# A change to a kernel

A Trainium2 kernel in raw Bass. Each change is traced through the code before it is run; then its result is given, and at the end why.

## The inputs

From the reference program:

~~~python
D_MODEL = 1024
BATCH = 1
SEQ = 512
DEPTH = 2
HEAD_DIM = 64
H_A = D_MODEL // HEAD_DIM
KV_A = 4
G_A = H_A // KV_A
WINDOW_A = 128
BLOCK_A = 128
H_B = D_MODEL // HEAD_DIM
DILATED_GROUPS = ((128, 1), (512, 4), (2048, 16))
N_GROUPS_B = len(DILATED_GROUPS)
BLOCK_B = 64
D_FF = -(-8 * D_MODEL // (3 * 256)) * 256
RMS_EPS = 1e-6
NEG = -1e30
CTX_LEN = 256
GRID_W = 64
F_GROUPS = 4
F_GROUP_DIM = D_MODEL // 16
F_WIDTH = F_GROUPS * F_GROUP_DIM
G_HEADS = 4
G_HEAD_DIM = D_MODEL // 16
G_WIDTH = G_HEADS * G_HEAD_DIM
CHUNK = 128
A_HEADS = 8
A_NOPE = D_MODEL // 16
A_ROPE = D_MODEL // 32
A_V = D_MODEL // 16
A_QK = A_NOPE + A_ROPE
A_WIDTH = A_HEADS * A_V
Q_LORA = D_MODEL // 4
KV_LORA = D_MODEL // 8
MIX_WIDTH = F_WIDTH + G_WIDTH + A_WIDTH
IN_WIDTH = 2 * F_WIDTH + 3 * G_WIDTH + Q_LORA + KV_LORA + A_ROPE + A_WIDTH
ROPE_BASE = 10000.0
EPS = 1e-6
Q_BLOCK = 128
_drawn_inputs = setup_inputs
def setup_inputs(seed=0):
    out = dict(first_inputs(seed))
    for name, value in second_inputs(seed + 1).items():
        if name != "x":
            out[name + "_2"] = value
    return out
def setup_inputs(seed=0):
    import zlib
    import numpy as np
    out = dict(_drawn_inputs(seed))
    spreads = {}
    factors = {'norm_mix': 4.547,
     'sink_a': 4.811,
     'norm_final': 2.728,
     'ctx_2': 8.0,
     'c_ctx_2': 3.093,
     'b_mod_2': 5.935,
     'norm_g_2': 7.586,
     'g_ln_g_2': 8.0,
     'g_bs_2': 8.0,
     'q_a_g_2': 8.0,
     'w_uq_2': 3.103,
     'kv_a_g_2': 8.0,
     'q_norm_g_2': 8.0,
     'k_norm_g_2': 8.0}
    for name, (base, spread) in spreads.items():
        noise = np.random.default_rng([zlib.crc32(name.encode()), seed]).standard_normal(out[name].shape)
        drawn = base * np.exp(spread * noise) if base else spread * noise
        out[name] = __import__('jax').numpy.asarray(drawn.astype(out[name].dtype))
    for name, factor in factors.items():
        out[name] = (out[name] * factor).astype(out[name].dtype)
    return out
~~~

## The kernel

This version passes the check below. Parts that the changes do not touch are left out, as marked.

~~~python
import numpy as np
from concourse import bass, mybir
from concourse.alu_op_type import AluOpType as ALU
F32 = mybir.dt.float32
F32R = mybir.dt.float32r
ACT = mybir.ActivationFunctionType
AX = mybir.AxisListType
P = 128
D_MODEL = 1024
KT = D_MODEL // P
SEQ = 512
TT = SEQ // P
CTX = 256
# ... lines 14 to 16 left out
HD = 64
D_FF = 2816
FT = D_FF // P
WIN = 128
DIL = 4
MT = 3 * KT
A_HEADS, A_NOPE, A_ROPE, A_V = 8, 64, 32, 64
A_QK = A_NOPE + A_ROPE
BIG = 1e32
RING = 4
LEAD = 3
MROWS = 5
def stream_plan():
# ... lines 30 to 38 stand in the diff
    s += [("down", 0, j) for j in range(FT)]
    for p in range(8):
        for g in range(3):
            s += [("bq", g, p), ("bk", g, p), ("bv", g, p), ("mod", *mod.pop(0))]
    s += [("ob", t) for t in range(KT)]
# ... lines 44 to 56 left out
def natural(ap):
# ... lines 58 to 62 left out
class Core:
    def __init__(self, nc, io, V_):
        self.nc, self.io, self.V_ = nc, io, V_
        self.T, self.V, self.A, self.G, self.S = nc.tensor, nc.vector, nc.scalar, nc.gpsimd, nc.sync
        sb = self.sb
        self.ps = nc.alloc_psum_tensor("ps", [P, 8, 512], F32)
        off = (nc.sbuf_base + 31) // 32 * 32
        self.w_lo = nc.alloc_sbuf_tensor("w_lo", [P, RING, 1024], F32R)
# ... lines 71 to 74 left out
        self.ident = sb("ident", [P, P])
# ... lines 76 to 79 left out
        self.modraw = [sb(f"modraw{l}", [P, MT * 4]) for l in range(2)]
        self.modv = sb("modv", [P, 2, MT, 2])
        self.amul = sb("amul", [P, 2, KT, 2])
        self.r_tok = sb("r_tok", [P, 3, NT])
        self.RB1 = sb("RB1", [P, SEQ])
        self.RB = sb("RB", [P, ALLT])
# ... lines 86 to 89 left out
        self.w_low = nc.alloc_semaphore("w_low")
        self.w_used = nc.alloc_semaphore("w_used")
        self.d_const = nc.alloc_semaphore("d_const")
        self.d_x = [nc.alloc_semaphore(f"d_x{i}") for i in range(4)]
        self.d_y = nc.alloc_semaphore("d_y")
        self.d_out = nc.alloc_semaphore("d_out")
        self.ones_set = nc.alloc_semaphore("ones_set")
        self.c_high = nc.alloc_semaphore("c_high")
        self.c_low = nc.alloc_semaphore("c_low")
# ... lines 99 to 102 left out
        self.inverted = Count(nc, "inverted")
# ... lines 104 to 109 left out
    def ctx(self, name, shape, dt=F32):
        size = int(np.prod(shape[1:])) * 4
        t = self.nc.alloc_sbuf_tensor_at(name, shape, dt, offset=self.offset)
        self.offset += (size + 31) // 32 * 32
        return t
    def vcol(self, name, i=0):
        return self.vec[:, self.V_[name] + i * KT:self.V_[name] + (i + 1) * KT]
    def flat(self, bank, start, n):
        return self.ps[:, :, :].rearrange("p b n -> p (b n)")[:, bank * 512 + start:bank * 512 + start + n]
    def split_high(self, n):
        if n < NB:
# ... lines 121 to 135 stand in the diff
    def feat_chunk(self, n, out, h, ks):
        wh, wl = self.weights(n, KT)
        for k in ks:
            ins = self.mm3(out, wh[:, k, :], wl[:, k, :], h[0][:, k, :], h[1][:, k, :], k == 0, k == KT - 1)
        return ins
    def mod_chunk(self, n, out, ks):
        wh, wl = self.weights(n, KT)
        for k in ks:
            self.T.matmul(out[:, 0:4], wh[:, k, :], self.c4[:, k, :], start=k == 0, stop=False)
            ins = self.T.matmul(out[:, 0:2], wl[:, k, :], self.c4[:, k, 0:2], start=False, stop=k == KT - 1)
        return ins
    def sum_rows(self, bank, src, start, stop):
        return self.T.matmul(self.flat(bank, 0, src.shape[-1]), self.ones[:, :], src, start=start, stop=stop)
class Count:
    def __init__(self, nc, name):
        self.h = nc.alloc_semaphore(name)
# ... lines 152 to 156 left out
def sync_stream(c):
    S, w = c.S, c.io["wstream"]
    for n in range(NB):
        if n >= RING:
            S.wait_ge(c.w_used, n + 1 - RING)
# ... lines 162 to 168 left out
class Begin:
# ... lines 170 to 184 left out
    def tensor(self):
        c = self.c
        T = c.T
        T.wait_ge(c.ones_set, 1)
        T.wait_ge(c.d_const, 48)
        for k in range(2 * KT):
            T.wait_ge(c.squared.h, self.sq0 + k + 1)
            src = c.sq[:, k % 2, 0:SEQ] if k < KT else c.sq[:, k % 2, 0:CTX]
            c.sum_rows(0 if k < KT else 2, src, k % KT == 0, k % KT == KT - 1).then_inc(c.summed.h, 1)
        T.wait_ge(c.c_low, 1)
        T.wait_ge(c.h_low.h, self.hl0 + KT)
        T.wait_ge(c.rooted.h, self.st0 + 2)
    def vector(self):
        c, h = self.c, self.h
        V, gain = c.V, c.vcol("norm_mix", 0)
# ... lines 200 to 215 left out
        A, gain, cv = c.A, c.vcol("norm_mix", 0), c.V_["c"]
# ... lines 217 to 241 left out
        self.c, self.n0, self.nb, self.act, self.order = c, n0, nb, act, order
        self.h, self.gain, self.norder = h, gain, norder
        self.banks, self.late_at = banks, late_at
# ... lines 245 to 254 left out
        c, (ah, al) = self.c, self.act
        T = c.T
# ... lines 257 to 298 left out
        V = c.V
# ... lines 300 to 331 left out
        A = c.A
# ... lines 333 to 360 left out
        V, RB1, r12 = c.V, c.RB1[:, :], c.RB[:, 0:SEQ]
# ... lines 362 to 370 left out
        A, r12 = c.A, c.RB[:, 0:SEQ]
# ... lines 372 to 376 left out
        V, RB1 = c.V, c.RB1[:, :]
# ... lines 378 to 383 left out
class Units:
# ... lines 385 to 387 left out
        sem = lambda what: c.nc.alloc_semaphore(name + what)
        self.scored, self.turned, self.summed_v, self.out_turned = sem("scored"), sem("turned"), sem("summed_v"), sem("out_turned")
        self.biased, self.out_normed, self.out_low = sem("biased"), sem("out_normed"), sem("out_low")
        self.exped, self.copied, self.out_high = sem("exped"), sem("copied"), sem("out_high")
        self.sink_in, self.sink_exped = sem("sink_in"), sem("sink_exped")
        self.evacuated, self.mod_out, self.bias_made = sem("evacuated"), sem("mod_out"), sem("bias_made")
        self.v_made, self.v_turned, self.d_tables = sem("v_made"), sem("v_turned"), sem("d_tables")
        self.prob = [c.ctx(name + f"prob{i}", [P, width]) for i in range(2)]
        self.probT = [c.ctx(name + f"probT{i}", [P, width]) for i in range(2)]
        self.nm = [c.ctx(name + f"nm{i}", [P, 8]) for i in range(2)]
        self.den = [c.ctx(name + f"den{i}", [P, 8]) for i in range(2)]
        self.tmp8 = c.ctx(name + "tmp8", [P, 8])
        self.osb = c.ctx(name + "osb", [P, 512])
    def score(self, u, pieces):
        T = self.c.T
        if u >= self.nbuf:
            T.wait_ge(self.biased, u - self.nbuf + 1)
        for start, width, q, k in pieces:
            ins = T.matmul(self.c.flat(self.s_bank + u % self.nbuf, start, width), q, k, start=True, stop=True)
        ins.then_inc(self.scored, 1)
    def bias_and_max(self, u, n, bias):
        c = self.c
        c.V.wait_ge(self.scored, u + 1)
        if u >= 2:
            c.V.wait_ge(self.turned, u - 1)
        c.V.tensor_tensor_reduce(self.prob[u % 2][:, 0:n], c.flat(self.s_bank + u % self.nbuf, 0, n), bias,
                                 -(HD ** -0.5), 3e38, ALU.add, ALU.min,
                                 self.nm[u // 8 % 2][:, u % 8:u % 8 + 1]).then_inc(self.biased, 1)
    def exp(self, u, n):
        A, par, s = self.c.A, u // 8 % 2, u % 8
        A.wait_ge(self.biased, u + 1)
        A.activation(self.prob[u % 2][:, 0:n], self.prob[u % 2][:, 0:n], ACT.Exp, bias=self.nm[par][:, s:s + 1],
                     scale=-1.0, accum_out=self.den[par][:, s:s + 1]).then_inc(self.exped, 1)
    def turn_probs(self, u, n):
        c = self.c
        c.T.wait_ge(self.exped, u + 1)
        if u >= self.nbuf:
            c.T.wait_ge(self.copied, u - self.nbuf + 1)
        for k in range(n // P):
            ins = c.T.transpose(c.flat(self.t_bank + u % self.nbuf, k * P, P), self.prob[u % 2][:, k * P:(k + 1) * P],
                                c.ident[:, :])
        ins.then_inc(self.turned, 1)
    def copy_probs(self, u, n):
        c = self.c
        c.A.wait_ge(self.turned, u + 1)
        if u >= 2:
            c.A.wait_ge(self.summed_v, u - 1)
        c.A.activation(self.probT[u % 2][:, 0:n], c.flat(self.t_bank + u % self.nbuf, 0, n),
                       ACT.Copy).then_inc(self.copied, 1)
    def values(self, u, vs, col):
        c = self.c
        c.T.wait_ge(self.copied, u + 1)
        if u % 8 == 0 and u:
            c.T.wait_ge(self.out_normed, u // 8)
        for k, v in enumerate(vs):
            ins = c.T.matmul(c.flat(self.o_bank, col, HD), self.probT[u % 2][:, k * P:(k + 1) * P], v,
                             start=k == 0, stop=k == len(vs) - 1)
        ins.then_inc(self.summed_v, 1)
    def norm_out(self, tile, sink, spread):
        c, par = self.c, tile % 2
        V = c.V
# ... lines 449 to 459 left out
        V.tensor_tensor(self.osb[:, :].rearrange("p (u d) -> p u d", u=8),
                        c.flat(self.o_bank, 0, 512).rearrange("p (u d) -> p u d", u=8),
                        spread(self.den[par][:, :]), ALU.mult).then_inc(self.out_normed, 1)
    def exp_sinks(self, tile):
        c = self.c
        c.A.wait_ge(self.sink_in, tile + 1)
        c.A.activation(self.tmp8[:, :], self.tmp8[:, :], ACT.Exp).then_inc(self.sink_exped, 1)
    def turn_out(self, tile):
        c = self.c
        c.T.wait_ge(self.out_normed, tile + 1)
        if tile:
            c.T.wait_ge(self.out_low, tile)
        for b in range(4):
            ins = c.T.transpose(c.flat(self.ot_bank, b * P, P), self.osb[:, b * P:(b + 1) * P], c.ident[:, :])
        ins.then_inc(self.out_turned, 1)
    def write_high(self, tile, dst):
        c = self.c
        c.A.wait_ge(self.out_turned, tile + 1)
        c.A.activation(dst[:, tile * 512:(tile + 1) * 512], c.flat(self.ot_bank, 0, 512),
                       ACT.Copy).then_inc(self.out_high, 1)
    def write_low(self, tile, dst, hi):
        c = self.c
        c.V.wait_ge(self.out_high, tile + 1)
        cols = slice(tile * 512, (tile + 1) * 512)
        c.V.tensor_tensor(dst[:, cols], c.flat(self.ot_bank, 0, 512), hi[:, cols].bitcast(F32),
                          ALU.subtract).then_inc(self.out_low, 1)
    def turn_values(self, vT, bank, count):
        c = self.c
        c.T.wait_ge(self.v_made, count)
        for t in range(TT):
# ... lines 490 to 639 stand in the diff
        self.c, self.n0, self.h, self.ah, self.al, self.x_done = c, n0, h, ah, al, x_done
        self.dist = c.ctx("dist1", [P, DIL * self.NK])
        self.bias = [c.ctx(f"bias1_{i}", [P, self.NK]) for i in range(2)]
        self.qT = [[c.ctx(f"dqT{i}{g}", [P, SEQ]) for g in range(3)] for i in range(2)]
        self.kT = [[c.ctx(f"dkT{i}{g}", [P, SEQ]) for g in range(3)] for i in range(2)]
        self.vS = [[c.ctx(f"dvS{i}{g}", [P, DIL, P]) for g in range(3)] for i in range(2)]
        self.at = Units(c, "da_", 1, self.NK, 64)
        self.vT = c.ctx("dvT", [P, SEQ])
        self.pb = (6, 7)
    def project(self, j, s):
        c, at, n = self.c, self.at, self.n0 + 12 * j + s
        T, bank = c.T, self.pb[s % 2]
        T.wait_ge(c.w_low, n + 1)
        i = 12 * j + s - 2
        if i >= 0 and i % 4 == 3:
            T.wait_ge(at.mod_out, i // 4 + 1)
        elif i >= 0:
            T.wait_ge(at.evacuated, i // 4 * 3 + i % 4 + 1)
        if s % 4 == 3:
            c.mod_chunk(n, c.ps[:, bank, :], range(KT)).then_inc(c.w_used, 1)
            at.turn_values(self.vT, self.pb[(s - 1) % 2], j * 3 + s // 4 + 1)
        else:
            c.feat_chunk(n, c.ps[:, bank, :], self.h, range(KT)).then_inc(c.w_used, 1)
    def attend(self, tile, s):
        at, par, base = self.at, tile % 2, tile * 8
        q, k, v = self.qT[par], self.kT[par], self.vS[par]
        if s == 0:
            self.c.T.wait_ge(at.evacuated, tile * 9 + 9)
        if s < 8:
            e, r = s // 4, s % 4
            rows, own = slice(HD * e, HD * e + HD), slice(r * P, (r + 1) * P)
# ... lines 671 to 675 left out
        if 2 <= s <= 9:
            e, r = (s - 2) // 4, (s - 2) % 4
            cols = slice(HD * e, HD * e + HD)
# ... lines 679 to 682 left out
    def tensor(self):
        for j in range(9):
            for s in range(12):
                if j < 8:
                    self.project(j, s)
                if j:
                    self.attend(j - 1, s)
    def vector(self):
        c, at = self.c, self.at
        V = c.V
        for j in range(9):
            tile, par = j - 1, j % 2
            for s in range(12):
                g, what = s // 4, s % 4
# ... lines 697 to 700 left out
                elif j < 8:
                    V.wait_ge(c.w_used, self.n0 + j * 12 + s + 1)
                    src = c.ps[:, self.pb[s % 2], :]
                    if what == 2:
                        V.tensor_tensor(self.vT[:, :], src, c.RB[:, 0:SEQ], ALU.mult).then_inc(at.v_made, 1)
                    else:
                        dst = (self.qT, self.kT)[what][par][g]
# ... lines 708 to 716 left out
    def make_bias(self, tile, s):
        c, at, u = self.c, self.at, tile * 8 + s
        if u >= 2:
            c.A.wait_ge(at.biased, u - 1)
        c.A.activation(self.bias[s % 2][:, :], self.dist[:, s % 4 * self.NK:(s % 4 + 1) * self.NK], ACT.Copy,
                       scale=c.slope[:, 16 + tile * 2 + s // 4:17 + tile * 2 + s // 4]).then_inc(at.bias_made, 1)
    def scalar(self):
        c, at = self.c, self.at
        A = c.A
# ... lines 726 to 756 left out
        self.c, self.n0, self.h, self.mod = c, n0, h, mod
# ... lines 758 to 761 left out
        sem = lambda what: c.nc.alloc_semaphore(name + what)
# ... lines 763 to 775 left out
        T = c.T
# ... lines 777 to 804 left out
        V, rb = c.V, c.RB[:, 0:SEQ]
# ... lines 806 to 821 left out
        A = c.A
# ... lines 823 to 847 left out
    def last(self):
        self.c.T.wait_ge(self.m_low, FT)
def vector_modulation(c, rows_out):
    V, vec, V_ = c.V, c.vec, c.V_
# ... lines 852 to 869 left out
ROWS = (("cq", 0), ("cq", 1), ("ckv", 0), ("gg", 0), ("gg", 1), ("gu", 0), ("gu", 1), ("fg", 0), ("fg", 1),
        ("ag", 0), ("ag", 1), ("ag", 2), ("ag", 3))
class Layer:
    def __init__(self, c, l, n0, sems, final):
        self.c, self.l, self.n0, self.final, self.e = c, l, n0, final, sems
# ... lines 875 to 880 left out
        L = f"l{l}_"
# ... lines 882 to 901 left out
        after = c.offset
# ... lines 903 to 913 left out
        at = lambda name, shape, off, dt=F32: nc.alloc_sbuf_tensor_at(L + name, shape, dt, offset=off)
# ... lines 915 to 923 left out
        self.kT = c.ctx(L + "kT", [A_QK, A_HEADS, ALLT])
        self.qT = c.ctx(L + "qT", [A_QK, A_HEADS, ALLT])
        self.vS = c.ctx(L + "vS", [P, NT, A_HEADS * A_V])
        stage2 = c.offset
        sem = lambda what: nc.alloc_semaphore(L + what)
# ... lines 929 to 972 left out
        A = c.A
        for sem, some in ((self.d_s2, self.loads2), (self.d_s1, self.loads)):
# ... lines 975 to 984 left out
        V = c.V
# ... lines 986 to 1004 left out
        for lo, n, cond, _ in self.parts:
# ... lines 1006 to 1010 left out
        c, e, n0 = self.c, self.e, self.n0
        T, ps = c.T, c.ps
# ... lines 1013 to 1025 left out
        for lo, nn in ((0, SEQ), (SEQ, CTX)):
# ... lines 1027 to 1031 left out
        for i, (what, kk) in enumerate(ROWS):
# ... lines 1033 to 1063 left out
        T, bank, tiles = c.T, 0 if i < 2 else 1, self.width(ROWS[i][0]) // P
# ... lines 1065 to 1072 left out
        c, e, n0 = self.c, self.e, self.n0
        A = c.A
# ... lines 1075 to 1082 left out
        for i, (what, kk) in enumerate(ROWS):
# ... lines 1084 to 1114 left out
        c, e, n0, nt = self.c, self.e, self.n0, self.nt
        V, st, ng = c.V, self.st, self.nt * 4
# ... lines 1117 to 1138 left out
        for kk in range(2):
# ... lines 1140 to 1145 left out
        V, st, ng, gains, gcol = c.V, self.st, self.nt * 4, self.gains, self.gcol
# ... lines 1147 to 1171 left out
        T, ps, tm = c.T, c.ps, self.tm
# ... lines 1173 to 1215 left out
        V = c.V
# ... lines 1217 to 1239 left out
        A = c.A
# ... lines 1241 to 1260 left out
        T, ps = c.T, c.ps
# ... lines 1262 to 1290 left out
        A, ps = c.A, c.ps
# ... lines 1292 to 1333 left out
        V = c.V
# ... lines 1335 to 1345 left out
        V, (what, t) = c.V, self.jobs[i]
# ... lines 1347 to 1370 left out
        T, n = c.T, self.n0 + 18
# ... lines 1372 to 1389 left out
        V = c.V
# ... lines 1391 to 1410 left out
        A = c.A
# ... lines 1412 to 1423 left out
    def tensor(self):
        self.tensor_in()
        self.tensor_mix()
        self.tensor_heads()
        self.c.T.wait_ge(self.e.copied_out.h, self.co0 + self.nj)
        for j in self.joints:
            j.tensor()
        self.tensor_out()
# ... lines 1432 to 1461 left out
        self.projected, self.evacuated, self.job_squared = count("projected"), count("heads_evacuated"), count("job_squared")
        self.job_summed, self.job_rooted, self.finished = count("job_summed"), count("job_rooted"), count("finished")
        self.heads_turned, self.copied_out = count("heads_turned"), count("copied_out")
        self.queries, self.exped, self.out_high = count("j_queries"), count("j_exped"), count("j_out_high")
        self.maxed, self.copied, self.out_normed = count("j_maxed"), count("j_copied"), count("j_out_normed")
        self.gated, self.out_low = count("j_gated"), count("j_out_low")
        self.scored, self.turned = count("j_scored"), count("j_turned")
        self.summed_v, self.out_turned = count("j_summed_v"), count("j_out_turned")
class Joint:
    def __init__(self, layer, t0, nqb, nk, k0):
        self.y, self.c, self.e = layer, layer.c, layer.e
        self.t0, self.nqb, self.nk, self.k0 = t0, nqb, nk, k0
        c, e, spare = self.c, self.e, layer.spare
        L, units, top = f"j{layer.l}{t0}_", 8 * nqb, c.offset
        at = lambda name, off: c.nc.alloc_sbuf_tensor_at(L + name, [P, nk], F32, offset=off)
        self.qc = c.ctx(L + "qc", [A_QK, A_HEADS, P])
        self.prob = [at(f"prob{i}", spare + i * ALLT * 4) for i in range(2)]
        self.probT = [at("probT0", spare + 2 * ALLT * 4)[:, :], c.sq[:, 0, 0:nk]]
        self.nm = c.ctx(L + "nm", [P, A_HEADS])
        self.den = c.ctx(L + "den", [P, A_HEADS])
        self.rden = c.ctx(L + "rden", [P, A_HEADS])
        self.osb = c.ctx(L + "osb", [P, 512])
# ... lines 1484 to 1491 left out
    def turn_probs(self, u):
        c, e = self.c, self.e
        c.T.wait_ge(e.exped.h, self.ex0 + u + 1)
        if u:
            c.T.wait_ge(e.copied.h, self.cp0 + u)
        for k in range(self.nk // P):
            ins = c.T.transpose(c.flat(4, k * P, P), self.prob[u % 2][:, k * P:(k + 1) * P], c.ident[:, :])
        ins.then_inc(e.turned.h, 1)
    def sum_values(self, u):
        c, e, s, b = self.c, self.e, u % 8, u // 8
        c.T.wait_ge(e.copied.h, self.cp0 + u + 1)
        if s == 0 and b:
            c.T.wait_ge(e.out_normed.h, self.on0 + b)
        n = self.nk // P
        for k in range(n):
            ins = c.T.matmul(c.ps[:, 6, s * A_V:(s + 1) * A_V], self.probT[u % 2][:, k * P:(k + 1) * P],
                             self.y.vS[:, self.k0 // P + k, s * A_V:(s + 1) * A_V], start=k == 0, stop=k == n - 1)
        ins.then_inc(e.summed_v.h, 1)
    def tensor(self):
        c, e = self.c, self.e
        T = c.T
        cut = [(0, min(self.nk, 512))] + ([(512, self.nk - 512)] if self.nk > 512 else [])
# ... lines 1514 to 1536 left out
    def copy_probs(self, u):
        c, e = self.c, self.e
        c.V.wait_ge(e.turned.h, self.tr0 + u + 1)
        if u >= 2:
            c.V.wait_ge(e.summed_v.h, self.pv0 + u - 1)
        c.V.tensor_copy(self.probT[u % 2][:, 0:self.nk], c.flat(4, 0, self.nk)).then_inc(e.copied.h, 1)
    def vector(self):
        c, e, y = self.c, self.e, self.y
        V = c.V
        by_head = lambda ap: ap.rearrange("p (h d) -> p h d", h=A_HEADS)
        gt = c.sq[:, 1, 0:512].rearrange("p (f n) -> p f n", f=4)
        for u in range(self.units + 6):
# ... lines 1549 to 1568 left out
            if s == 5 and b:
                V.wait_ge(e.out_high.h, self.hi0 + b)
                V.tensor_tensor(y.m_lo[:, 4:8, self.cols(b - 1)], gt, y.m_hi[:, 4:8, self.cols(b - 1)].bitcast(F32),
                                ALU.subtract).then_inc(e.out_low.h, 1)
    def scalar(self):
        c, e, y = self.c, self.e, self.y
        A = c.A
        gt = c.sq[:, 1, 0:512].rearrange("p (f n) -> p f n", f=4)
        for u in range(self.units + 4):
            b, s = u // 8, u % 8
            if u < self.units:
                if s == 0:
                    if b:
                        A.wait_ge(e.scored.h, self.sc0 + u)
                    A.activation(self.qc[:, :, :], y.qT[:, :, self.cols(b)], ACT.Copy).then_inc(e.queries.h, 1)
                A.wait_ge(e.maxed.h, self.mx0 + u + 1)
                if u >= 2:
                    A.wait_ge(e.turned.h, self.tr0 + u - 1)
                A.activation(self.prob[u % 2][:, :], c.flat((0, 2)[u % 2], 0, self.nk), ACT.Exp, bias=self.nm[:, s:s + 1],
                             accum_out=self.den[:, s:s + 1]).then_inc(e.exped.h, 1)
            if s == 3 and b:
                A.wait_ge(e.gated.h, self.ga0 + b)
                A.activation(y.m_hi[:, 4:8, self.cols(b - 1)], gt, ACT.Copy).then_inc(e.out_high.h, 1)
        A.wait_ge(e.out_low.h, self.lo0 + self.nqb)
def build(nc, io, V_):
    c = Core(nc, io, V_)
    T, S = c.T, c.S
    h = (c.ctx("h_hi", [P, KT, SEQ], F32R), c.ctx("h_lo", [P, KT, SEQ], F32R))
    begin = Begin(c, h)
    body = c.offset
    ah, al = c.ctx("a_hi", [P, KT * SEQ], F32R), c.ctx("a_lo", [P, KT * SEQ], F32R)
# ... lines 1600 to 1606 stand in the diff
    n += 2 * FT
    f_banks = (0, 1, 6, 7, 2, 3, 4, 5)
    f0_out = OutProjection(c, n, FT, (f0.mh, f0.ml), natural, h, c.vcol("norm_mix", 1), residues, f_banks, 4)
    n += FT
# ... lines 1611 to 1627 left out
    assert n + 52 == NB
    begin.sync()
    sync_stream(c)
    S.wait_ge(c.x_added.h, c.x_added.n)
    S.dma_start(io["out"], c.x[:, :, :]).then_inc(c.d_out, 16)
    S.wait_ge(c.d_out, 16)
# ... lines 1634 to 1640 stand in the diff
    da_out.tensor(da.free_banks, da.written, lambda: None)
    f1.tensor()
    f1_out.tensor(f1.begin, f1.late, f1.last)
    l0.tensor()
    l1.tensor()
# ... lines 1646 to 1670 left out
def shape_constants():
# ... lines 1672 to 1674 left out
    dist0 = np.where(rel <= WIN, -rel, -BIG)
    t = 4 * j[:, None]
    keys = np.concatenate([DIL * np.arange(P) + r for r in range(DIL)])
    cols = []
# ... lines 1679 to 1700 left out
    half = A_ROPE // 2
# ... lines 1702 to 1712 left out
def lay_out(x):
    g = {n: np.asarray(v) for n, v in x.items()}
    colblk = lambda w, t: w[:, t * P:(t + 1) * P].reshape(KT, P, P).transpose(1, 0, 2).reshape(P, 1024)
# ... lines 1716 to 1718 left out
    wa = g["w_qkv_a"][0]
    waq, wak, wav = wa[:, :1024][:, qa], wa[:, 1024:1280], wa[:, 1280:1536]
# ... lines 1721 to 1723 left out
    o = dict(f=0, fg=256, gu=512, gv=768, gg=1024, cq=1280, ckv=1536, kr=1664, ag=1696)
    tokcols = np.concatenate([np.arange(256), np.arange(o["gv"], o["gv"] + 256)])
    feat = np.concatenate([np.arange(o[nme], o[nme] + w) for nme, w in
                           (("cq", 256), ("ckv", 128), ("gg", 256), ("gu", 256), ("fg", 256), ("ag", 512))])
    blocks = []
    for kind, *w in PLAN:
# ... lines 1730 to 1736 stand in the diff
            b = colblk(g["w_mod_2"][w[0]], w[1])
        elif kind == "modrow":
            first = (MT - 4 * MROWS + 4 * w[0]) * P
            b = g["w_mod_2"][1][w[1] * 2 * P:(w[1] + 1) * 2 * P, first:first + 4 * P]
            b = b.reshape(2, P, 4 * P).transpose(1, 0, 2).reshape(P, 1024)
        elif kind == "oa":
# ... lines 1743 to 1766 left out
    def add(name, a):
# ... lines 1768 to 1793 left out
def kernel(**inputs):
# ... lines 1795 to 1798 left out
    io = {n: nc.dram_tensor("in_" + n, a.shape, F32, kind="ExternalInput").ap() for n, a in arr.items()}
    io["out"] = nc.dram_tensor("out", (P, KT, SEQ), F32, kind="ExternalOutput").ap()
# ... lines 1801 to 1804 left out
~~~

## The check

Each version is built for the chip and then run in the instruction-level simulator with its race detector on. The run must end, and the outputs must be finite and agree with the reference within bounds. A version can fail by a data race, a semaphore race, a deadlock, NaN or inf, wrong values, a read of memory that it has not written, or a refusal by the build. The simulator fills memory that was never written with NaN and refuses most reads of bytes that still belong to an earlier tile.

## Change 1, to the kernel above

~~~diff
--- before.py
+++ after.py
@@ -30,9 +30,9 @@
     s = []
     mod = [(0, t) for t in range(MT)]
     mod1 = [(1, t) for t in range(MT)]
-    for m in range(2):
-        s += [("ak", m), ("av", m)] + [("aq", 4 * m + i) for i in range(4)]
-        s += [("mod", *mod1.pop(0)) for _ in range(2)]
+    s += [("ak", 0), ("av", 0), ("av", 1)] + [("aq", i) for i in range(4)]
+    s += [("ak", 1)] + [("aq", i) for i in range(4, 8)]
+    s += [("mod", *mod1.pop(0)) for _ in range(4)]
     s += [("oa", t) for t in range(KT)]
     for j in range(FT):
         s += [("gate", 0, j), ("up", 0, j)]
@@ -121,15 +121,15 @@
             self.A.wait_ge(self.landed[n % RING], 16 * (n // RING + 1))
             self.A.activation(self.w_hi[:, n % RING, :], self.w_raw[:, n % RING, :],
                               ACT.Copy).then_inc(self.w_high, 1)
-    def mm3(self, out, wh, wl, ah, al, start, stop, w_is_lhs=True):
-        T = self.T
+    def mm3(self, out, wh, wl, ah, al, start, stop, w_is_lhs=True, shared=False):
+        T, skip = self.T, dict(skip_group_check=True) if shared else {}
         if w_is_lhs:
             T.matmul(out, wh, ah, start=start, stop=False)
             T.matmul(out, wh, al, start=False, stop=False)
             return T.matmul(out, wl, ah, start=False, stop=stop)
-        T.matmul(out, ah, wh, start=start, stop=False)
-        T.matmul(out, ah, wl, start=False, stop=False)
-        return T.matmul(out, al, wh, start=False, stop=stop)
+        T.matmul(out, ah, wh, start=start, stop=False, **skip)
+        T.matmul(out, ah, wl, start=False, stop=False, **skip)
+        return T.matmul(out, al, wh, start=False, stop=stop, **skip)
     def weights(self, n, groups):
         return (self.w_hi[:, n % RING, :].rearrange("p (k m) -> p k m", k=groups),
                 self.w_lo[:, n % RING, :].rearrange("p (k m) -> p k m", k=groups))
@@ -490,150 +490,305 @@
             ins = c.T.transpose(c.ps[:, bank, t * P:(t + 1) * P], vT[:, t * P:(t + 1) * P], c.ident[:, :])
         ins.then_inc(self.v_turned, 1)
 class WindowAttention:
+    UNITS = 32
+    DONE = [min(64, (5 * (u + 1) + 1) // 2 if u < 16 else 40 + 2 * (u - 15)) for u in range(UNITS)]
     def __init__(self, c, n0, h, ah, al):
         self.c, self.n0, self.h, self.ah, self.al = c, n0, h, ah, al
         self.dist = c.ctx("dist0", [P, 3 * P])
         self.bias = [[c.ctx(f"bias0_{i}{e}", [P, 3 * P]) for e in range(2)] for i in range(2)]
-        self.kT = c.ctx("kT", [P, SEQ])
-        self.vS = c.ctx("vS", [P, TT, P])
+        self.kT = [c.ctx(f"kT{m}", [P, SEQ]) for m in range(2)]
         self.qT = [c.ctx(f"qT{i}", [P, SEQ]) for i in range(2)]
+        self.vS = c.ctx("vS", [P, TT, 256])
         self.sinks = c.ctx("sinks", [P, 64])
-        self.at = Units(c, "wa_", 2, 3 * P, 64)
-        self.vT = c.ctx("vT", [P, SEQ])
-        self.pb = (6, 7)
+        self.prob = [c.ctx(f"wprob{i}", [P, 2, 3 * P]) for i in range(2)]
+        self.probT = [c.ctx(f"wprobT{i}", [P, 2, 3 * P]) for i in range(2)]
+        self.nm = [c.ctx(f"wnm{i}", [P, 8]) for i in range(2)]
+        self.den = [c.ctx(f"wden{i}", [P, 8]) for i in range(2)]
+        self.tmp8 = c.ctx("wtmp8", [P, 8])
+        self.rden = c.ctx("wrden", [P, 8, HD])
+        self.RD = c.ctx("wRD", [P, SEQ])
+        self.osb = c.ctx("wosb", [P, SEQ])
+        sem = lambda what: c.nc.alloc_semaphore("wa_" + what)
+        self.r_turned, self.r_out, self.v_out = sem("r_turned"), sem("r_out"), sem("v_out")
+        self.evacuated, self.mod_out = sem("evacuated"), sem("mod_out")
+        self.bias_made, self.d_tables = sem("bias_made"), sem("d_tables")
+        self.scored, self.biased, self.exped = sem("scored"), sem("biased"), sem("exped")
+        self.turned, self.copied, self.summed_v = sem("turned"), sem("copied"), sem("summed_v")
+        self.sink_in, self.sink_exped, self.inverse = sem("sink_in"), sem("sink_exped"), sem("inverse")
+        self.spread, self.spread_out, self.out_normed = sem("spread"), sem("spread_out"), sem("out_normed")
+        self.out_high, self.out_low = sem("out_high"), sem("out_low")
+    CHUNKS = (("q", 1), ("q", 2), ("q", 3), ("k", 1), ("q", 4), ("q", 5), ("q", 6), ("q", 7))
     @staticmethod
-    def unit(s):
-        b, e = s // 2, s % 2
+    def keys(u):
+        b = u % 4
         lo, hi = max(b - 1, 0), min(b + 1, TT - 1)
-        return b, e, lo, hi - lo + 1
-    def chunk(self, m, cpos, ks):
-        c, at, n = self.c, self.at, self.n0 + 8 * m + cpos
-        T, bank = c.T, self.pb[cpos % 2]
-        if ks[0] == 0:
-            T.wait_ge(c.w_low, n + 1)
-            if cpos < 2 and m:
-                T.wait_ge(at.mod_out, m * 2 - 1 + cpos)
-            elif 2 <= cpos < 8:
-                T.wait_ge(at.evacuated, m * 6 + cpos - 1)
-        if cpos >= 6:
-            ins = c.mod_chunk(n, c.ps[:, bank, :], ks)
-        else:
-            ins = c.feat_chunk(n, c.ps[:, bank, :], self.h, ks)
-        if ks[-1] == KT - 1:
+        return b, lo, hi - lo + 1
+    def first_unit(self, tile):
+        if tile == 0:
+            return 2
+        return 3 + self.CHUNKS.index(("q", tile))
+    def spread_chunk(self, tile):
+        x = (self.DONE[min(4 * tile + 4, self.UNITS - 1)] + 7) // 8
+        return 9 if x == 8 else x
+    def tensor(self):
+        c = self.c
+        T, ps, n0 = c.T, c.ps, self.n0
+        T.wait_ge(c.w_low, n0 + 1)
+        c.feat_chunk(n0, ps[:, 6, :], self.h, range(KT)).then_inc(c.w_used, 1)
+        T.wait_ge(c.inverted.h, 1)
+        for t in range(TT):
+            ins = T.transpose(ps[:, 7, t * P:(t + 1) * P], c.RB[:, t * P:(t + 1) * P], c.ident[:, :])
+        ins.then_inc(self.r_turned, 1)
+        for half in range(2):
+            T.wait_ge(c.w_low, n0 + 2 + half)
+            wh, wl = c.weights(n0 + 1 + half, 4)
+            for t in range(TT):
+                ts = slice(t * P, (t + 1) * P)
+                for k in range(4):
+                    kk = 4 * half + k
+                    ins = c.mm3(c.flat(0, t * 256, 256), wh[:, k, :], wl[:, k, :], self.h[0][:, kk, ts],
+                                self.h[1][:, kk, ts], kk == 0 and t % 2 == 0, kk == KT - 1 and t % 2 == 1,
+                                w_is_lhs=False, shared=True)
             ins.then_inc(c.w_used, 1)
-    def scores(self, u, i):
-        b, e, lo, nk = self.unit(u % 8)
-        rows = slice(HD * e, HD * e + HD)
-        self.at.score(u, [(0, nk * P, self.qT[i % 2][rows, b * P:(b + 1) * P],
-                           self.kT[rows, lo * P:(lo + nk) * P])])
+        T.wait_ge(c.w_low, n0 + 4)
+        T.wait_ge(self.r_out, 1)
+        c.feat_chunk(n0 + 3, ps[:, 7, :], self.h, range(KT)).then_inc(c.w_used, 1)
+        done = 0
+        for u in range(self.UNITS + 2):
+            goal = self.DONE[u] if u < self.UNITS else 64
+            half = (done + goal) // 2
+            if u == 0:
+                self.slices(0, half)
+            if u < self.UNITS:
+                self.scores(u)
+            if u % 4 == 1 and u > 4:
+                self.spread_out_of(u // 4 - 1)
+            if u:
+                self.slices(done, half)
+            if 1 <= u <= self.UNITS:
+                self.turn_probs(u - 1)
+            self.slices(half, goal)
+            if 28 <= u < self.UNITS:
+                self.modulation(u - 28)
+            if u >= 2:
+                self.sum_values(u - 2)
+            done = goal
+    def slices(self, a, b):
+        c = self.c
+        for i in range(a, b):
+            x, k = i // 8, i % 8
+            n = self.n0 + 4 + x
+            if k == 0:
+                c.T.wait_ge(c.w_low, n + 1)
+                c.T.wait_ge(self.evacuated, x + 1)
+                for tile in range(8):
+                    if self.spread_chunk(tile) == x:
+                        c.T.wait_ge(self.spread_out, tile + 1)
+            ins = c.feat_chunk(n, c.ps[:, 6 + x % 2, :], self.h, [k])
+            if k == 7:
+                ins.then_inc(c.w_used, 1)
+    def modulation(self, i):
+        c, n = self.c, self.n0 + 12 + i
+        c.T.wait_ge(c.w_low, n + 1)
+        if i == 0:
+            c.T.wait_ge(self.evacuated, 9)
+        c.mod_chunk(n, c.ps[:, 6, 4 * i:4 * i + 4], range(KT)).then_inc(c.w_used, 1)
+    def scores(self, u):
+        c, tile = self.c, u // 4
+        T = c.T
+        b, lo, nk = self.keys(u)
+        if b == 0:
+            if tile == 0:
+                T.wait_ge(self.v_out, 1)
+            T.wait_ge(self.evacuated, self.first_unit(tile))
+        if u:
+            T.wait_ge(self.biased, 2 * u)
+        for k in range(nk):
+            for e in range(2):
+                rows = slice(HD * e, HD * e + HD)
+                ins = T.matmul(c.ps[:, e, k * P:(k + 1) * P], self.qT[tile % 2][rows, b * P:(b + 1) * P],
+                               self.kT[tile // 4][rows, (lo + k) * P:(lo + k + 1) * P], start=True, stop=True)
+        ins.then_inc(self.scored, 1)
+    def turn_probs(self, u):
+        T, (b, lo, nk) = self.c.T, self.keys(u)
+        T.wait_ge(self.exped, 2 * u + 2)
+        if u:
+            T.wait_ge(self.copied, u)
+        for e in range(2):
+            for k in range(nk):
+                ins = T.transpose(self.c.ps[:, 2 + e, k * P:(k + 1) * P], self.prob[u % 2][:, e, k * P:(k + 1) * P],
+                                  self.c.ident[:, :])
+        ins.then_inc(self.turned, 1)
     def sum_values(self, u):
-        _, e, lo, nk = self.unit(u % 8)
-        self.at.values(u, [self.vS[:, lo + k, HD * e:HD * e + HD] for k in range(nk)], u % 8 * HD)
-    def tensor(self):
-        c, at = self.c, self.at
-        T = c.T
-        for m in range(2):
-            for cpos in range(3):
-                self.chunk(m, cpos, range(KT))
-            at.turn_values(self.vT, self.pb[1], m + 1)
-            for i in range(4):
-                tile = m * 4 + i
-                for s in range(8):
-                    if i < 3:
-                        self.chunk(m, 3 + i, [s])
-                    else:
-                        self.chunk(m, 6 + s // 4, [2 * (s % 4), 2 * (s % 4) + 1])
-                    u = tile * 8 + s
-                    if s == 0:
-                        T.wait_ge(at.evacuated, m * 6 + 3 + i)
-                    self.scores(u, i)
-                    if s >= 1:
-                        at.turn_probs(u - 1, self.unit(s - 1)[3] * P)
-                    if s >= 2:
-                        self.sum_values(u - 2)
-                    if s == 3 and i > 0:
-                        at.turn_out(tile - 1)
-                at.turn_probs(tile * 8 + 7, self.unit(7)[3] * P)
-                self.sum_values(tile * 8 + 6)
-                self.sum_values(tile * 8 + 7)
-            at.turn_out(m * 4 + 3)
-    def evacuate(self, m, cpos):
-        c, at = self.c, self.at
-        V, src = c.V, c.ps[:, self.pb[cpos % 2], :]
-        V.wait_ge(c.w_used, self.n0 + m * 8 + cpos + 1)
-        if cpos == 1:
-            V.tensor_tensor(self.vT[:, :], src, c.RB[:, 0:SEQ], ALU.mult).then_inc(at.v_made, 1)
-            V.wait_ge(at.v_turned, m + 1)
-            V.tensor_copy(self.vS[:, :, :].rearrange("p t n -> p (t n)"), src).then_inc(at.evacuated, 1)
-        else:
-            dst = self.kT if cpos == 0 else self.qT[cpos % 2]
-            V.tensor_tensor(dst[:, :], src, c.RB[:, 0:SEQ], ALU.mult).then_inc(at.evacuated, 1)
+        T, tile, (b, lo, nk) = self.c.T, u // 4, self.keys(u)
+        T.wait_ge(self.copied, u + 1)
+        if b == 0 and tile >= 2:
+            T.wait_ge(self.out_normed, tile - 1)
+        for k in range(nk):
+            for e in range(2):
+                rows, col = slice(HD * e, HD * e + HD), (2 * (tile // 4) + e) * HD
+                ins = T.matmul(self.c.ps[rows, 4 + tile % 2, b * P:(b + 1) * P], self.vS[:, lo + k, col:col + HD],
+                               self.probT[u % 2][:, e, k * P:(k + 1) * P], start=k == 0, stop=k == nk - 1)
+        ins.then_inc(self.summed_v, 1)
+    def spread_out_of(self, tile):
+        c, x = self.c, self.spread_chunk(tile)
+        c.T.wait_ge(self.inverse, tile + 1)
+        c.T.wait_ge(self.evacuated, min(x + 1, 10))
+        if tile == 7:
+            c.T.wait_ge(self.spread_out, 7)
+        for b in range(4):
+            ins = c.T.transpose(c.ps[:, 6 + x % 2, b * P:(b + 1) * P],
+                                self.rden[:, 2 * b:2 * b + 2, :].rearrange("p e d -> p (e d)"), c.ident[:, :])
+        ins.then_inc(self.spread, 1)
+    def evacuate(self, x):
+        c = self.c
+        what, i = (("k", 0), ("q", 0)) [x] if x < 2 else self.CHUNKS[x - 2]
+        bank = 6 + x % 2
+        c.V.wait_ge(c.w_used, self.n0 + (1, 4)[x] if x < 2 else self.n0 + 4 + x - 1)
+        dst = self.kT[i] if what == "k" else self.qT[i % 2]
+        c.V.tensor_tensor(dst[:, :], c.ps[:, bank, :], c.RB[:, 0:SEQ], ALU.mult).then_inc(self.evacuated, 1)
     def vector(self):
-        c, at = self.c, self.at
+        c = self.c
         V = c.V
-        V.wait_ge(at.d_tables, 32)
-        for m in range(2):
-            for cpos in range(3):
-                self.evacuate(m, cpos)
-            for i in range(4):
-                tile = m * 4 + i
-                V.wait_ge(at.bias_made, tile + 1)
-                for s in range(8):
-                    b, e, lo, nk = self.unit(s)
-                    off = P * (lo - b + 1)
-                    at.bias_and_max(tile * 8 + s, nk * P, self.bias[i % 2][e][:, off:off + nk * P])
-                    if s == 6 and i > 0:
-                        at.write_low(tile - 1, self.al, self.ah)
-                if i < 3:
-                    self.evacuate(m, 3 + i)
-                at.norm_out(tile, self.sinks[:, tile * 8:tile * 8 + 8],
-                            lambda r: r.unsqueeze(2).broadcast_to([P, 8, HD]))
-            at.write_low(m * 4 + 3, self.al, self.ah)
+        self.evacuate(0)
+        V.wait_ge(self.r_turned, 1)
+        V.tensor_copy(c.r_tok[:, 0, 0:TT], c.ps[:, 7, :].rearrange("p (t n) -> p t n", t=TT)[:, :, 0]).then_inc(self.r_out, 1)
+        V.wait_ge(self.d_tables, 32)
+        self.evacuate(1)
+        done = 0
+        for u in range(self.UNITS + 4):
+            goal = self.DONE[u] if u < self.UNITS else 64
+            if u < self.UNITS:
+                self.bias_and_max(u)
+            if u % 4 == 0 and u:
+                self.sink_sum(u // 4 - 1)
+            if 1 <= u <= self.UNITS:
+                self.copy_probs(u - 1)
+            if u % 4 == 0 and u:
+                self.invert(u // 4 - 1)
+            for x in range(done // 8, goal // 8):
+                self.evacuate(2 + x)
+            if u % 4 == 2 and u > 4:
+                self.norm_out(u // 4 - 1)
+            if u % 4 == 3 and u > 4:
+                self.low_out(u // 4 - 1)
+            done = goal
+    def bias_and_max(self, u):
+        c, tile, (b, lo, nk) = self.c, u // 4, self.keys(u)
+        V, off = c.V, P * (lo - b + 1)
+        if b == 0:
+            V.wait_ge(self.bias_made, tile + 1)
+        V.wait_ge(self.scored, u + 1)
+        if u >= 2:
+            V.wait_ge(self.turned, u - 1)
+        for e in range(2):
+            V.tensor_tensor_reduce(self.prob[u % 2][:, e, 0:nk * P], c.ps[:, e, 0:nk * P],
+                                   self.bias[tile % 2][e][:, off:off + nk * P], -(HD ** -0.5), 3e38, ALU.add, ALU.min,
+                                   self.nm[tile % 2][:, 2 * b + e:2 * b + e + 1]).then_inc(self.biased, 1)
+    def copy_probs(self, u):
+        c, nk = self.c, self.keys(u)[2]
+        c.V.wait_ge(self.turned, u + 1)
+        if u >= 2:
+            c.V.wait_ge(self.summed_v, u - 1)
+        c.V.tensor_copy(self.probT[u % 2][:, :, 0:nk * P], c.ps[:, 2:4, 0:nk * P]).then_inc(self.copied, 1)
+    def sink_sum(self, tile):
+        c, par = self.c, tile % 2
+        c.V.wait_ge(self.exped, 8 * tile + 8)
+        c.V.tensor_tensor(self.tmp8[:, :], self.nm[par][:, :], self.sinks[:, tile * 8:tile * 8 + 8],
+                          ALU.add).then_inc(self.sink_in, 1)
+    def invert(self, tile):
+        V, den = self.c.V, self.den[tile % 2][:, :]
+        V.wait_ge(self.sink_exped, tile + 1)
+        V.tensor_tensor(den, den, self.tmp8[:, :], ALU.add)
+        V.drain()
+        V.reciprocal(den, den)
+        V.drain()
+        if tile:
+            V.wait_ge(self.spread, tile)
+        V.tensor_copy(self.rden[:, :, :], den.unsqueeze(2).broadcast_to([P, 8, HD])).then_inc(self.inverse, 1)
+    def norm_out(self, tile):
+        V = self.c.V
+        V.wait_ge(self.summed_v, 4 * tile + 4)
+        V.wait_ge(self.spread_out, tile + 1)
+        if tile:
+            V.wait_ge(self.out_high, tile)
+        V.tensor_tensor(self.osb[:, :], self.c.ps[:, 4 + tile % 2, :], self.RD[:, :], ALU.mult).then_inc(self.out_normed, 1)
+    def low_out(self, tile):
+        V, cols = self.c.V, slice(tile * SEQ, (tile + 1) * SEQ)
+        V.wait_ge(self.out_high, tile + 1)
+        V.tensor_tensor(self.al[:, cols], self.osb[:, :], self.ah[:, cols].bitcast(F32), ALU.subtract).then_inc(self.out_low, 1)
     def make_bias(self, tile):
-        c, at = self.c, self.at
+        c = self.c
         if tile >= 2:
-            c.A.wait_ge(at.biased, tile * 8 - 8)
+            c.A.wait_ge(self.biased, 8 * tile - 8)
         for e in range(2):
             ins = c.A.activation(self.bias[tile % 2][e][:, :], self.dist[:, :], ACT.Copy,
                                  scale=c.slope[:, tile * 2 + e:tile * 2 + e + 1])
-        ins.then_inc(at.bias_made, 1)
+        ins.then_inc(self.bias_made, 1)
+    def exp(self, u):
+        A, par, (b, lo, nk) = self.c.A, u // 4 % 2, self.keys(u)
+        for e in range(2):
+            s, p = 2 * b + e, self.prob[u % 2][:, e, 0:nk * P]
+            A.wait_ge(self.biased, 2 * u + e + 1)
+            if b == 0 and e == 0 and u >= 8:
+                A.wait_ge(self.inverse, u // 4 - 1)
+            A.activation(p, p, ACT.Exp, bias=self.nm[par][:, s:s + 1], scale=-1.0,
+                         accum_out=self.den[par][:, s:s + 1]).then_inc(self.exped, 1)
     def scalar(self):
-        c, at = self.c, self.at
+        c, n0 = self.c, self.n0
         A = c.A
-        A.dma_start(self.dist[:, :], c.io["dist0"]).then_inc(at.d_tables, 16)
-        A.dma_start(self.sinks[:, :], c.io["sinks"]).then_inc(at.d_tables, 16)
-        A.wait_ge(at.d_tables, 32)
-        for m in range(2):
-            n = self.n0 + 8 * m + LEAD
-            for cpos in range(3):
-                c.split_high(n + cpos)
-            self.make_bias(m * 4)
-            for i in range(4):
-                tile = m * 4 + i
-                if i < 3:
-                    c.split_high(n + 3 + i)
-                    self.make_bias(tile + 1)
-                for s in range(8):
-                    at.exp(tile * 8 + s, self.unit(s)[3] * P)
-                    if s >= 1:
-                        at.copy_probs(tile * 8 + s - 1, self.unit(s - 1)[3] * P)
-                    if s == 5 and i > 0:
-                        at.write_high(tile - 1, self.ah)
-                    if i == 3 and s in (3, 7):
-                        c.split_high(n + 6 + s // 4)
-                at.copy_probs(tile * 8 + 7, self.unit(7)[3] * P)
-                at.exp_sinks(tile)
-            for q in range(2):
-                A.wait_ge(c.w_used, self.n0 + m * 8 + 6 + q + 1)
-                A.activation(c.modraw[1][:, (m * 2 + q) * 4:(m * 2 + q) * 4 + 4], c.ps[:, self.pb[q], 0:4],
-                             ACT.Copy).then_inc(at.mod_out, 1)
-            at.write_high(m * 4 + 3, self.ah)
+        A.dma_start(self.dist[:, :], c.io["dist0"]).then_inc(self.d_tables, 16)
+        A.dma_start(self.sinks[:, :], c.io["sinks"]).then_inc(self.d_tables, 16)
+        c.split_high(n0 + 3)
+        A.wait_ge(self.d_tables, 32)
+        self.make_bias(0)
+        c.split_high(n0 + 4)
+        A.wait_ge(self.r_out, 1)
+        A.wait_ge(c.w_used, n0 + 3)
+        for t in range(TT):
+            ins = A.activation(self.vS[:, t, :], c.flat(0, t * 256, 256), ACT.Copy, scale=c.r_tok[:, 0, t:t + 1])
+        ins.then_inc(self.v_out, 1)
+        c.split_high(n0 + 5)
+        split = n0 + 6
+        for u in range(self.UNITS + 4):
+            if u < self.UNITS:
+                self.exp(u)
+            if u % 4 == 0 and u:
+                A.wait_ge(self.sink_in, u // 4)
+                A.activation(self.tmp8[:, :], self.tmp8[:, :], ACT.Exp).then_inc(self.sink_exped, 1)
+            if u % 4 == 1 and u > 4:
+                self.copy_spread(u // 4 - 1)
+            if u % 4 == 2 and u > 4:
+                tile = u // 4 - 1
+                A.wait_ge(self.out_normed, tile + 1)
+                A.activation(self.ah[:, tile * SEQ:(tile + 1) * SEQ], self.osb[:, :], ACT.Copy).then_inc(self.out_high, 1)
+            if u % 4 == 2 and u < 28:
+                self.make_bias(u // 4 + 1)
+            free = 4 + (self.DONE[u - 1] // 8 if 1 <= u <= self.UNITS else 0 if u == 0 else 8) + max(0, min(4, u - 28))
+            while split < n0 + 4 + free and split < n0 + 16 + LEAD:
+                c.split_high(split)
+                split += 1
+            if u == self.UNITS:
+                A.wait_ge(c.w_used, n0 + 16)
+                A.activation(c.modraw[1][:, 0:16], c.ps[:, 6, 0:16], ACT.Copy).then_inc(self.mod_out, 1)
+        assert split == n0 + 16 + LEAD
+    def copy_spread(self, tile):
+        c = self.c
+        c.A.wait_ge(self.spread, tile + 1)
+        if tile:
+            c.A.wait_ge(self.out_normed, tile)
+        c.A.activation(self.RD[:, :], c.ps[:, 6 + self.spread_chunk(tile) % 2, :], ACT.Copy).then_inc(self.spread_out, 1)
     def free_banks(self):
-        self.c.T.wait_ge(self.at.evacuated, 12)
-        self.c.T.wait_ge(self.at.mod_out, 4)
-        self.c.T.wait_ge(self.at.out_low, 7)
+        self.c.T.wait_ge(self.biased, 64)
+        self.c.T.wait_ge(self.copied, 32)
+        self.c.T.wait_ge(self.evacuated, 10)
+        self.c.T.wait_ge(self.out_low, 6)
     def written(self):
-        self.c.T.wait_ge(self.at.out_low, 8)
+        self.c.T.wait_ge(self.spread_out, 8)
+        self.c.T.wait_ge(self.out_normed, 8)
+        self.c.T.wait_ge(self.out_low, 7)
+    def last(self):
+        self.c.T.wait_ge(self.out_low, 8)
 class DilatedAttention:
     NK = SEQ + 2 * P
     def __init__(self, c, n0, h, ah, al, x_done):
@@ -1600,7 +1755,7 @@
     wa = WindowAttention(c, 0, h, ah, al)
     n = 16
     banks = (2, 3, 4, 5, 6, 7, 0, 1)
-    wa_out = OutProjection(c, n, KT, (ah, al), natural, h, c.vcol("norm_ffn", 0), natural, banks, 6)
+    wa_out = OutProjection(c, n, KT, (ah, al), natural, h, c.vcol("norm_ffn", 0), natural, range(KT), 4)
     n += KT
     c.offset = body
     f0 = SwiGlu(c, n, "f0", h, False)
@@ -1634,7 +1789,7 @@
     gpsimd_stream(c)
     begin.tensor()
     wa.tensor()
-    wa_out.tensor(wa.free_banks, wa.written, lambda: None)
+    wa_out.tensor(wa.free_banks, wa.written, wa.last)
     f0.tensor()
     f0_out.tensor(f0.begin, f0.late, f0.last)
     da.tensor()
@@ -1730,7 +1885,7 @@
         if kind == "ak":
             b = colblk(wak, w[0])
         elif kind == "av":
-            b = colblk(wav, w[0])
+            b = wav[w[0] * 512:(w[0] + 1) * 512].reshape(4, P, 256).transpose(1, 0, 2).reshape(P, 1024)
         elif kind == "aq":
             b = colblk(waq, w[0])
         elif kind == "mod":
~~~

### Trace

**Step 1. The hunks.**
- `stream_plan`: the sixteen window chunks become ak0, av0, av1, aq0..3, ak1, aq4..7, then four `mod` chunks.
- `mm3`: gains `shared`, passing `skip_group_check` on the non-lhs path.
- `WindowAttention`: rewritten. A unit is now a pair of heads (32 units). Scores use banks 0,1; turned probabilities 2,3; outputs 4,5; projections, spread and modulation 6,7. It has its own semaphores, `DONE`, `spread_chunk`, `r_tok` and `vS` in token layout.
- `build`: `wa_out` takes banks `range(KT)`, 4, and `wa.last`.
- `lay_out`: "av" becomes a block of 512 rows by 256 columns.

**Step 2. Weight order and layout.** `CHUNKS` is q1, q2, q3, k1, q4..q7, read at `n0 + 4 + x`. The plan puts aq1 at index 4, ak1 at 7, aq7 at 11 and mods at 12..15, so they agree. For "av", `wav[w*512:(w+1)*512]` reshaped to (4,128,256) and transposed gives [128,1024]. `weights(n, 4)` reads it as four groups of 256, and `kk = 4 * half + k` picks the matching rows. Closed.

**Step 3. V accumulation in shared banks.** `flat(0, t * 256, 256)` puts t=0,1 in bank 0 and t=2,3 in bank 1. Is t=1 lost or added to old data? Its first matmul has start False. The start at t=0 comes earlier and clears the whole bank's bits, so t=1 overwrites. The Trainium skill's PSUM page allows this idiom: the first-matmul flag only on the first matmul in the bank, with disjoint columns. No later start touches the bank during half 1, since `kk == 0` holds only in half 0. Sound.

**Step 4. `r_tok` and the prologue.** T waits `c.inverted.h, 1`, transposes `c.RB` into bank 7 and increments `r_turned`. V copies column 0 of each block into `r_tok[:, 0, 0:4]` and increments `r_out`. T waits `r_out` before chunk n0+3 overwrites bank 7. A waits `r_out` and `w_used >= 3`, writes `vS`, then signals `v_out`. `scores(0)` waits `v_out` before writing banks 0,1. `evacuate(0)` waits `w_used` 1 and `evacuate(1)` waits 4, matching chunks 0 and 3. The lines where Begin increments `inverted` are left out.

**Step 5. `DONE` by hand.** For u=0..15: 3, 5, 8, 10, 13, 15, 18, 20, 23, 25, 28, 30, 33, 35, 38, 40. From u=16 it rises by 2: u=16 gives 42, u=20 gives 50, u=23 gives 56, u=24 gives 58, u=25 gives 60, u=26 gives 62, u=27 gives 64. Projection slices 8x..8x+7 form chunk x in bank `6 + x % 2`.

**Step 6. Query buffers.** Is `qT[i % 2]` overwritten too soon? q2 ends at slice 16, evacuated by V at u=6 after `scored >= 7`; tile 0 used units 0..3. q4 is evacuated at u=15, when tile 2 (8..11) has been scored. q7 comes at u=27, and tile 5 (20..23) is finished. `first_unit` gives 3,4,5,7,8,9,10 for tiles 1..7, the right evacuation counts. Nothing there.

**Step 7. Probabilities and sums.** `scores(u)` waits `biased >= 2u`, so banks 0,1 are free. V waits `turned >= u-1` before reusing `prob[u%2]`; T waits `copied >= u` for banks 2,3; V waits `summed_v >= u-1` for `probT`. `den` is guarded by `inverse >= u//4 - 1`, `rden` by `spread`, `RD` by `out_normed`, and `osb` by `out_high`. `make_bias(2)` waits `biased >= 8`, covering units 0..3. Output rows 0..63 and 64..127 are different quadrants, so their starts do not clear each other.

**Step 8. The spread, first trips.** `spread_out_of(tile)` runs at u = 4*tile+5 and borrows the bank of chunk x before x starts.
- Tile 0, u=5: `DONE[4]` = 13, x = 20//8 = 2, bank 6. It waits `evacuated >= 3`, chunk 0's evacuation (V's u=2). Chunk 1 is in bank 7. Chunk 2 later waits `spread_out >= 1`.
- Tile 1, u=9: `DONE[8]` = 23, x=3, bank 7, `evacuated >= 4`, chunk 1. T's slice 24 in the same trip waits `spread_out >= 2`, which A produces in trip 9 after `exp(9)`. That needs nothing that T issues later. It proceeds.
- Tile 2, u=13: 33, x=5, `evacuated >= 6`, chunk 3, ended at slice 31 in trip 12. It proceeds.
- Tiles 3 and 4: 42 gives x=6, 50 gives x=7, waiting 7 and 8, meaning chunks 4 and 5. Both have ended.

**Step 9. The spread of tile 5.** At u=25, is the awaited evacuation already possible? `DONE[min(24, 31)]` = 58, and (58+7)//8 = 65//8 = 8. The line `return 9 if x == 8 else x` turns this into 9. Then `c.T.wait_ge(self.evacuated, min(x + 1, 10))` asks for 10.

The tenth increment of `evacuated` is `evacuate(9)`, which is `CHUNKS[7]`, q7. It waits `w_used >= n0 + 4 + 9 - 1` = n0+12, posted by chunk n0+11 at its k==7, slice 63. T issues slice 63 only when `goal` reaches 64, at u=27.

In trip 25 the order is `scores(25)`, then `spread_out_of(5)`, then `slices(58, ...)`. T has issued only slices 0..57 when it meets the wait. T's own later instructions are needed to satisfy it. Bank 7 for x=9 is also the bank chunk 7 is half-way through, so nothing could safely be written there at that time anyway.

**Step 10. Is there another way out?** `evacuated` is incremented only in `evacuate`, once per x. At T's trip 25, V can have evacuated 0..8 (chunk 6 ended with `DONE[23]` = 56), so the count is 9. V's trip 25 waits for `scored >= 26`, already issued, and `turned >= 24`, also issued. Its `copy_probs(24)` waits `turned >= 25`, from T's `turn_probs(24)`, which stands after the blocked wait. A stops at `copy_spread(5)` on `spread >= 6`. All three engines stand still on every schedule.

**Step 11. Tiles 6 and 7.** `DONE[28]` and `DONE[31]` are 64, x=8 becomes 9, and at u=29 and u=33 q7 would have ended. The substitution fits these, since modulation holds bank 6, but not tile 5.

**Step 12. Other places.** Weight splitting: at u, A splits up to n0+7+`DONE[u-1]//8`, needing `w_used` of n0+4+`DONE[u-1]//8`, reached by T's trip u-1. The four `mod` groups use separate columns of bank 6 one after another. New buffers stay smaller than DilatedAttention's printed ones, which start from the same `body` region. OutProjection's body is left out and is not reached.

**Step 13. Weighing.** No race or build refusal shows in the printed lines before unit 25. The wait in `spread_out_of(5)` depends on T's own slices 58..63, placed behind it, independent of timing. The forecast is a hang of T, V and A in the first attention block.

Verdict before the run: it deadlocks (chance of passing: 3 in 100).

### Result

The version deadlocked.

~~~text
DeadlockException: Deadlock detected!
simulate(): machine quiescent with 31 timeline(s) still parked — deadlock:
  core 0 I-14532: parked on SemWait { wait: SyncWait { sync_type: semaphore, id: 136, ant_name: Some("wa_turned"), wait_mode: sem_ge_imm, wait_value: Some(25), wait_reg: None }, receive_overhead_ns: 11 }
  core 0 I-17060: parked on SemWait { wait: SyncWait { sync_type: semaphore, id: 142, ant_name: Some("wa_spread"), wait_mode: sem_ge_imm, wait_value: Some(6), wait_reg: None }, receive_overhead_ns: 4 }
  core 0 I-2454: parked on SemWait { wait: SyncWait { sync_type: semaphore, id: 129, ant_name: Some("wa_evacuated"), wait_mode: sem_ge_imm, wait_value: Some(10), wait_reg: None }, receive_overhead_ns: 29 }
  core 0 I-263: parked on SemWait { wait: SyncWait { sync_type: semaphore, id: 106, ant_name: Some("w_used"), wait_mode: sem_ge_imm, wait_value: Some(12), wait_reg: None }, receive_overhead_ns: 0 }
[cut]
~~~

## Trying a fix

Step 9 found it: `wa_evacuated` 10 is T's wait in `spread_out_of(5)`, `wa_turned` 25 is V's, `wa_spread` 6 is A's. Only tiles 6 and 7 need the substituted 9. Tile 5 can borrow bank 6, if `modulation` then waits for `spread_out` 6.

~~~diff
--- before.py
+++ after.py
@@ -530,5 +530,5 @@
     def spread_chunk(self, tile):
         x = (self.DONE[min(4 * tile + 4, self.UNITS - 1)] + 7) // 8
-        return 9 if x == 8 else x
+        return 9 if tile >= 6 else x
     def tensor(self):
         c = self.c
@@ -593,4 +593,5 @@
         if i == 0:
             c.T.wait_ge(self.evacuated, 9)
+            c.T.wait_ge(self.spread_out, 6)
         c.mod_chunk(n, c.ps[:, 6, 4 * i:4 * i + 4], range(KT)).then_inc(c.w_used, 1)
     def scores(self, u):
~~~

Tile 5 keeps x = 8, so T waits for `evacuated` 9, which V posts in trip 23, and writes bank 6 after chunk 6 has left it. A copies that bank in trip 25, and the new wait holds the first modulation at u=28 until then. Tiles 6 and 7 keep bank 7. The remaining risk is a second fault behind unit 25, above all in the left-out body of `OutProjection` with its new banks. Chance of passing: 77 in 100.

The patched version passed the check.

The run confirms the cure and lets the program finish, though it was not run on a chip. The cycle is gone: tile 5 asks for an increment already earned. The wait on `spread_out` 6 was not tested alone; A issues `copy_spread(5)` before `exp(27)`, for which T waits in `turn_probs(27)` before the first modulation, so it likely states an order already there. The patch gives up no part of the change.

## Why change 1 failed

The rule comes from the code: an engine's stream cannot pass a wait whose increment depends, directly or through other engines, on its own later instructions.

Before the change this was kept: a projection chunk waited through `m * 6 + cpos - 1` for the evacuation of the chunk two before it, which T had already issued. No bank was lent to a spread in between.

A chip would hang too: the cycle lies in the emitted waits, and the Trainium skill's page on debugging hangs names unsatisfiable semaphore waits as a cause. Not run there.

The trace in hindsight. The forecast of a deadlock was right, and steps 9 and 10 decided it.

Step 9 is false in one aside: "the bank chunk 7 is half-way through". Slices 56 and 57 are issued by then, 2 of 8. Step 6's "q2 ends at slice 16" is off by one: its chunk is slices 8 to 15, and slice 15 is still issued in trip 6. Step 12's split bound leaves out `max(0, min(4, u - 28))`, which adds to it from u = 29. Step 1 calls a unit a pair of heads: a unit is one of the four query blocks of a pair. It also counts `r_tok` as the class's own, though `Core` allocates it, and gives the projections banks 6 and 7, though the value projection goes to banks 0 and 1. The cause depends on none of these.

Step 12's claim that the new buffers stay smaller than DilatedAttention's in the "same `body` region" rested partly on left-out lines, and it left OutProjection open; step 4 noted that the lines that increment `inverted` are left out. T reached trip 25, so its `inverted` wait was met. The failing run stopped before OutProjection, but the patched version differs only in the two edits and passed with the same buffers and OutProjection.

To carry over. When a change takes a wait count from a computed index, special cases included, compute the index and the count for every tile, and check that no increment needed depends, directly or through other engines, on work the waiting engine issues after the wait.
